# A change to a kernel

A Trainium2 kernel in Tile for eight cores. Each change is traced through the code before it is run; then its result is given, and at the end why.

## The inputs

From the reference program:

~~~python
D_MODEL = 1024
BATCH = 1
SEQ = 256
DEPTH = 1
RG_WIDTH = D_MODEL
RG_BLOCKS = 8
RG_CONV = 4
RG_C = 8.0
SG_WIDTH = D_MODEL
SG_GROUPS = 8
SG_CHUNK = 128
ATT_HEADS = 8
HEAD_DIM = D_MODEL // ATT_HEADS
ATT_WIDTH = ATT_HEADS * HEAD_DIM
MOBA_BLOCK = 256
MOBA_TOPK = 3
Q_CHUNK = 16
D_FF = 3 * D_MODEL
FFN_CONV = 3
LN_EPS = 1e-5
DEEPNORM_ALPHA = (2 * DEPTH) ** 0.25
DEEPNORM_BETA = (8 * DEPTH) ** -0.25
NEG = -1e30
IN_WIDTHS = (RG_WIDTH, RG_WIDTH, SG_WIDTH, SG_WIDTH, ATT_WIDTH, ATT_WIDTH, ATT_WIDTH,
             D_MODEL, D_MODEL, D_MODEL)
D_IN = sum(IN_WIDTHS)
IN_SPLITS = tuple(sum(IN_WIDTHS[:i]) for i in range(1, len(IN_WIDTHS)))
kernel_name = "hybrid_rglru_gmlp_moba_deepnorm"
_first_inputs = setup_float32
_narrow_inputs = setup_float32
~~~

The reference program's inputs, by name, type and shape, before any split over the cores:

~~~text
x: bfloat16 [1, 256, 1024]
w_in: bfloat16 [1, 1024, 10240]
conv_rg_w: bfloat16 [1, 4, 1024]
conv_rg_b: bfloat16 [1, 1024]
w_rgate: bfloat16 [1, 8, 128, 128]
b_rgate: bfloat16 [1, 1024]
w_igate: bfloat16 [1, 8, 128, 128]
b_igate: bfloat16 [1, 1024]
lru_lambda: bfloat16 [1, 1024]
sgu_ln_g: bfloat16 [1, 1024]
sgu_ln_b: bfloat16 [1, 1024]
w_spatial: bfloat16 [1, 8, 128, 128]
b_spatial: bfloat16 [1, 8, 128]
w_out: bfloat16 [1, 1024, 1024]
ln_mix_g: bfloat16 [1, 1024]
ln_mix_b: bfloat16 [1, 1024]
w_ffn_up: bfloat16 [1, 1024, 6144]
conv_ffn_w: bfloat16 [1, 3, 3072]
conv_ffn_b: bfloat16 [1, 3072]
w_ffn_down: bfloat16 [1, 3072, 1024]
ln_ffn_g: bfloat16 [1, 1024]
ln_ffn_b: bfloat16 [1, 1024]
~~~

## The kernel

This version passes the check below.

~~~python
from concourse import bass, mybir
F32 = mybir.dt.float32
BF = mybir.dt.bfloat16
ACT = mybir.ActivationFunctionType
OP = mybir.AluOpType
GROUPS = [list(range(8))]
ALPHA = 2.0 ** 0.25
EPS = 1e-5
SCALE = 128.0 ** -0.5
NEG = -1e30
SV, Q, K, AX, V, SU, AG, GA, GS, GM = 3, 4, 5, 0, 6, 2, 1, 7, 8, 9
LOAD_ORDER = (SV, AX, Q, K, V, SU, AG, GA, GS, GM)
def input_shard_spec():
    ax = ("core_a", "core_b", "hbm")
    return {
        "w_rgate": (None, ax, None, None),
        "w_igate": (None, ax, None, None),
        "w_spatial": (None, ax, None, None),
        "b_spatial": (None, ax, None),
        "conv_rg_w": (None, None, ax),
        "conv_rg_b": (None, ax),
        "b_rgate": (None, ax),
        "b_igate": (None, ax),
        "lru_lambda": (None, ax),
        "sgu_ln_g": (None, ax),
        "sgu_ln_b": (None, ax),
        "w_out": (None, None, ax),
        "conv_ffn_w": (None, None, ax),
        "conv_ffn_b": (None, ax),
        "w_ffn_down": (None, ax, None),
    }
def kernel(tc, ins, outs):
    nc = tc.nc
    E = mybir.EngineType
    with (
        tc.sbuf_pool(name="sb", bufs=1) as sb,
        tc.psum_pool(name="pp", bufs=1) as pp,
    ):
        def P(n, shape=(128, 512), dt=F32):
            return pp.tile(list(shape), dt, name=f"P{n}", tag=f"P{n}")
        def S(name, shape, dt=BF):
            return sb.tile(list(shape), dt, name=name, tag=name)
        stat_all = S("stat_all", [128, 8, 12], F32)
        mer_all = [S(f"mer_all{i}", [128, 8, 128]) for i in range(2)]
        z_all = [S("z_all0", [128, 8, 130]), S("z_all1", [128, 8, 128])]
        zst_all = [S(f"zst_all{i}", [128, 9, 2], F32) for i in range(2)]
        zr_all = S("zr_all", [128, 2, 128])
        rc = [S(f"rc{j}", [128, n]) for j, n in enumerate((1026, 514, 512))]
        fin_all = [S(f"fin_all{i}", [64, 8, 256]) for i in range(2)]
        with tc.collective(
            replica_groups=GROUPS,
            shared_outs=[t[:] for t in (stat_all, *mer_all, zr_all, *rc, *fin_all)]
            + [t[:, 0:8] for t in zst_all]
            + [t[:, :, 0:128] for t in z_all],
            sems=15,
        ) as cc:
            with tc.manual_schedule(engines={E.PE, E.Activation, E.DVE, E.Pool, E.SP}):
                body(tc, nc, ins, outs, cc, cc.sems, P, S, stat_all, mer_all, z_all, zst_all, zr_all, rc, fin_all)
def body(tc, nc, ins, outs, cc, sem, P, S, stat_all, mer_all, z_all, zst_all, zr_all, rc, fin_all):
    ins = {k: v[:] for k, v in ins.items()}
    ve, sc, gp, pe, sy = nc.vector, nc.scalar, nc.gpsimd, nc.tensor, nc.sync
    AXX = mybir.AxisListType.X
    def bcast(dst, src, s, pat, kind="repeat"):
        return cc.remote_dma_broadcast_einops(dst, src, remote_sem=s, **{kind: pat})
    x_sb = S("x_sb", [128, 2, 1024])
    xin = ins["x"][0].rearrange("(i p) c -> p i c", p=128)
    sy.dma_start(out=x_sb[:, 0], in_=xin[:, 0])
    sc.dma_start(out=x_sb[:, 1], in_=xin[:, 1])
    pid_s = sy.partition_id()
    win = ins["w_in"][0].rearrange("(k p) (g c) -> p k g c", p=128, g=10)
    w = {g: S(f"w{g}", [128, 8, 128]) for g in LOAD_ORDER}
    def after(inst, *earlier):
        for e in earlier:
            tc.add_manual_dep(inst.ins, e.ins.name, mybir.DependencyInfo(
                mybir.DependencyClass.Sync, mybir.DependencyReason.DATA), reason="load order")
    def load_w(g, *earlier):
        if g in LOAD_ORDER[-2:]:
            for ks in (slice(0, 6), slice(6, 8)):
                sy.dma_start(out=w[g][:, ks], in_=win[:, ks, g, bass.ds(pid_s * 128, 128)])
            return
        after(sy.dma_start(out=w[g][:], in_=win[:, :, g, bass.ds(pid_s * 128, 128)]), *earlier)
    vecA = S("vecA", [5, 128])
    vecB = S("vecB", [3, 128])
    vec2 = S("vec2", [30, 128])
    wri = S("wri", [128, 2, 128])
    sc.dma_start(out=vecA[4:5], in_=ins["lru_lambda"])
    sc.dma_start(out=vecA[0:4], in_=ins["conv_rg_w"][0])
    for g in LOAD_ORDER[:3]:
        load_w(g)
    wsrc = S("wsrc", [128, 512])
    ve.memset(wsrc[:], 0.0)
    ident = S("ident", [128, 128])
    ve.memset(ident[:], 1.0)
    gp.affine_select(out=ident[:], in_=ident[:], pattern=[[-1, 128]], compare_op=OP.is_equal,
                     fill=0.0, base=0, channel_multiplier=1)
    gp.dma_start(out=vecB[0:1, :], in_=ins["conv_rg_b"])
    gp.dma_start(out=vecB[1:2, :], in_=ins["b_rgate"])
    gp.dma_start(out=vecB[2:3, :], in_=ins["b_igate"])
    gp.dma_start(out=wri[:, 0], in_=ins["w_rgate"][0, 0])
    gp.dma_start(out=wri[:, 1], in_=ins["w_igate"][0, 0])
    cmask = S("cmask", [128, 128])
    ve.memset(cmask[:], 0.0)
    gp.affine_select(out=cmask[:], in_=cmask[:], pattern=[[-1, 128]], compare_op=OP.is_ge,
                     fill=NEG, base=0, channel_multiplier=1)
    triu = S("triu", [128, 128])
    ve.memset(triu[:], 1.0)
    gp.affine_select(out=triu[:], in_=triu[:], pattern=[[1, 128]], compare_op=OP.is_ge,
                     fill=0.0, base=0, channel_multiplier=-1)
    wsp = S("wsp", [128, 128])
    gp.dma_start(out=wsp[:], in_=ins["w_spatial"][0, 0])
    bs_row = S("bs_row", [1, 128])
    gp.dma_start(out=bs_row[:], in_=ins["b_spatial"][0])
    gp.dma_start(out=vec2[28:29, :], in_=ins["sgu_ln_g"])
    gp.dma_start(out=vec2[29:30, :], in_=ins["sgu_ln_b"])
    gp.dma_start(out=vec2[0:9, :], in_=ins["conv_ffn_w"][0].rearrange("t (m c) -> (t m) c", c=128))
    gp.dma_start(out=vec2[9:12, :], in_=ins["conv_ffn_b"].rearrange("o (m c) -> (o m) c", c=128))
    gp.dma_start(out=vec2[12:20, :], in_=ins["ln_mix_g"].rearrange("o (m c) -> (o m) c", c=128))
    gp.dma_start(out=vec2[20:28, :], in_=ins["ln_mix_b"].rearrange("o (m c) -> (o m) c", c=128))
    scr = S("scr", [128, 1], F32)
    one = S("one", [128, 1], F32)
    ve.memset(one[:], 0.5)
    def table(f):
        sc.activation(scr[:], one[:], f)
    table(ACT.Softplus)
    def warm(n, bank=7):
        ps = P(bank)
        for _ in range(n):
            pe.matmul(ps[:], wsrc[:, 0:128], wsrc[:], start=True, stop=True)
    warm(6)
    ones_r = S("ones_r", [1, 128])
    ve.memset(ones_r[:], 1.0)
    ones_m = S("ones_m", [128, 128])
    ve.memset(ones_m[:], 1.0)
    mhalf = S("mhalf", [128, 1], F32)
    ve.memset(mhalf[:], -0.5)
    xpad = S("xpad", [128, 259])
    ve.memset(xpad[:, 0:3], 0.0)
    hpad = S("hpad", [128, 3, 258])
    ve.memset(hpad[:, :, 0:2], 0.0)
    sel = S("sel", [128, 4, 16, 4])
    ve.memset(sel[:], 0.0)
    inv = S("inv", [128, 1])
    ve.memset(inv[:], 1.0 / 1024)
    epsc = S("epsc", [128, 1], F32)
    ve.memset(epsc[:], EPS)
    for i in range(2):
        ve.memset(zst_all[i][:, 8, 0:1], 0.0)
        ve.memset(zst_all[i][:, 8, 1:2], EPS)
    sbc = [S(f"sbc{g}", [128, 3, 128]) for g in range(2)]
    cm = [S(f"cm{i}", [128, 128]) for i in range(2)]
    for t in (*sbc, *cm):
        gp.memset(t[:], 0.0)
    pid_v = ve.partition_id()
    identf = S("identf", [128, 128], F32)
    ve.tensor_copy(identf[:], ident[:])
    s16 = S("s16", [128, 16])
    with nc.allow_low_precision("exact 0/1 sums"):
        ve.tensor_reduce(s16[:], ident[:].rearrange("p (r t) -> p t r", t=16), AXX, OP.add)
    for q in range(4):
        ve.tensor_copy(sel[:, q, :, q], s16[:])
    b16 = S("b16", [128, 16], F32)
    ve.tensor_reduce(b16[:], ident[:].rearrange("p (h t q) -> p t h q", h=2, q=4), mybir.AxisListType.XY, OP.add)
    blk = S("blk", [128, 2, 16, 4], mybir.dt.float32r)
    ve.tensor_scalar(blk[:].rearrange("p h t q -> p t h q"), b16[:].unsqueeze(2).unsqueeze(3).broadcast_to([128, 16, 2, 4]),
                     1.0 / 1024, None, OP.mult)
    selm = S("selm", [128, 2, 16, 4])
    ve.tensor_scalar(selm[:].rearrange("p h t q -> p t h q"), s16[:].unsqueeze(2).unsqueeze(3).broadcast_to([128, 16, 2, 4]),
                     -1.0 / 1024, None, OP.mult)
    selo = S("selo", [128, 8, 16], F32)
    ve.tensor_copy(selo[:], identf[:, bass.ds(pid_v * 16, 16)].unsqueeze(1).broadcast_to([128, 8, 16]))
    selh = S("selh", [128, 2, 16, 4])
    for h in range(2):
        ve.tensor_copy(selh[:, h], ident[:].rearrange("p (q h t) -> p h t q", q=4, h=2)[:, h])
    oneh8 = S("oneh8", [8, 8, 16])
    ve.tensor_copy(oneh8[:], ident[0:8, 0:8].unsqueeze(2).broadcast_to([8, 8, 16]))
    oneh = S("oneh", [8, 2, 16, 4])
    ve.tensor_copy(oneh[:].rearrange("p h t q -> p h q t"),
                   ident[0:8, 0:8].rearrange("p (q h) -> p h q", h=2).unsqueeze(3).broadcast_to([8, 2, 4, 16]))
    xT = S("xT", [128, 8, 256])
    for i in range(2):
        tp = P(i, [128, 8, 128], BF)
        for k in range(8):
            pe.transpose(tp[:, k], x_sb[:, i, k * 128:(k + 1) * 128], ident[:])
        xt_done = ve.tensor_copy(xT[:, 0:4, i * 128:(i + 1) * 128], tp[:, 0:4])
        sc.copy(xT[:, 4:8, i * 128:(i + 1) * 128], tp[:, 4:8])
    load_w(LOAD_ORDER[3], xt_done)
    load_w(LOAD_ORDER[4])
    row8 = S("row8", [8, 4, 128])
    for n, nm in enumerate(("ln_mix_g", "ln_mix_b", "ln_ffn_g", "ln_ffn_b")):
        sy.dma_start(out=row8[:, n], in_=ins[nm].rearrange("o (r c) -> (o r) c", r=8))
    vA = P(2, [128, 6], BF)
    pe.transpose(vA[:, 0:5], vecA[:], ident[0:5, 0:5])
    vca = S("vca", [128, 5], F32)
    ve.tensor_copy(vca[:], vA[:, 0:5])
    sp = S("sp", [128, 1], F32)
    sc.activation(sp[:], vca[:, 4:5], ACT.Softplus, scale=-1.0)
    table(ACT.Gelu_apprx_tanh)
    sp4 = S("sp4", [128, 2], F32)
    ve.tensor_scalar(sp4[:, 0:1], sp[:], 4.0, None, OP.mult)
    ve.tensor_scalar(sp4[:, 1:2], sp[:], -4.0, None, OP.mult)
    dg = S("dg", [128, 4, 128])
    for k in range(4):
        ve.tensor_scalar(dg[:, k], ident[:], vca[:, k:k + 1], None, OP.mult)
    def proj(g, bank):
        ps = P(bank, [128, 256])
        for k in range(8):
            pe.matmul(ps[:], w[g][:, k], xT[:, k], start=(k == 0), stop=(k == 7))
        return ps
    def proj_tok(g, bank):
        ps = P(bank, [128, 2, 128])
        for i in range(2):
            for k in range(8):
                pe.matmul(ps[:, i], xT[:, k, i * 128:(i + 1) * 128], w[g][:, k], start=(k == 0), stop=(k == 7))
        return ps
    svps = proj_tok(SV, 6)
    sv = S("sv", [128, 2, 128], F32)
    sc.activation(sv[:], svps[:], ACT.Gelu_apprx_tanh)
    table(ACT.Exp)
    stat = S("stat", [128, 12], F32)
    for i in range(2):
        st_done = ve.bn_stats(stat[:, i * 6:(i + 1) * 6], sv[:, i])
    for g in LOAD_ORDER[5:]:
        load_w(g, *((st_done,) if g == LOAD_ORDER[5] else ()))
    inc = bcast(stat_all[:], stat[:], sem[0], "R p f -> S p R f")
    cc.wait_inc(sem[0], inc, acquire=[stat_all[:]])
    warm(2)
    ps = proj(AX, 4)
    ve.tensor_copy(xpad[:, 3:259], ps[:])
    vB = P(2, [128, 4], BF)
    pe.transpose(vB[:, 0:3], vecB[:], ident[0:3, 0:3])
    warm(1)
    cps = P(5, [128, 256])
    for k in range(4):
        pe.matmul(cps[:], dg[:, k], xpad[:, k:k + 256], start=(k == 0), stop=(k == 3))
    vcb = S("vcb", [128, 3], F32)
    ve.tensor_copy(vcb[:], vB[:, 0:3])
    xc = S("xc", [128, 256])
    ve.tensor_scalar(xc[:], cps[:], vcb[:, 0:1], None, OP.add)
    hb = S("hb", [128, 2], F32)
    ve.tensor_scalar(hb[:], vcb[:, 1:3], 0.5, None, OP.mult)
    ps = proj(Q, 0)
    qT = S("qT", [128, 256])
    sc.mul(qT[:], ps[:], SCALE)
    rg = P(6, [128, 2, 256])
    for j in range(2):
        pe.matmul(rg[:, j], wri[:, j], xc[:], start=True, stop=True)
    th = S("th", [128, 2, 256], F32)
    for j in range(2):
        sc.activation(th[:, j], rg[:, j], ACT.Tanh, bias=hb[:, j:j + 1], scale=0.5)
    a_t = S("a_t", [128, 256], F32)
    sc.activation(a_t[:], th[:, 0], ACT.Exp, bias=sp4[:, 1:2], scale=sp4[:, 1:2])
    tz = S("tz", [128, 256], F32)
    sc.activation(tz[:], th[:, 0], ACT.Tanh, bias=sp4[:, 0:1], scale=sp4[:, 0:1])
    wps = P(2, [128, 128], BF)
    pe.transpose(wps[:], wsp[:], ident[:])
    wT = S("wT", [128, 128])
    ve.tensor_mul(wT[:], wps[:], triu[:])
    ax_own = S("ax_own", [128, 256], F32)
    ve.tensor_scalar(ax_own[:].unsqueeze(1), xT[:, bass.ds(pid_v, 1), :], ALPHA, None, OP.mult)
    ps = proj(K, 1)
    kT = S("kT", [128, 256])
    ve.tensor_copy(kT[:], ps[:])
    ix = S("ix", [128, 256], F32)
    ve.scalar_tensor_tensor(ix[:], th[:, 1], 1.0, xc[:], OP.add, OP.mult)
    rps = P(3, [128, 2, 128])
    pe.matmul(rps[:, 0], ones_m[:], wT[:], start=True, stop=True)
    pe.matmul(rps[:, 1], ones_r[:], bs_row[:], start=True, stop=True)
    lgs = []
    for i in range(2):
        n = 128 * (i + 1)
        lg = P((2, 4)[i], [128, 256])
        pe.matmul(lg[:, n - 128:n], ident[:], cmask[:], start=True, stop=False, skip_group_check=True)
        lgs.append(lg)
    for i in range(2):
        n = 128 * (i + 1)
        if i:
            pe.matmul(lgs[i][:, 0:128], qT[:, 128:256], kT[:, 0:128], start=False, stop=False, skip_group_check=True)
        pe.matmul(lgs[i][:, n - 128:n], qT[:, i * 128:(i + 1) * 128], kT[:, n - 128:n], start=False, stop=True,
                  skip_group_check=True)
    nmax = S("nmax", [128, 2], F32)
    rsum = S("rsum", [128, 2], F32)
    rinv = S("rinv", [128, 2], F32)
    p = [S(f"p{i}", [128, 128 * (i + 1)]) for i in range(2)]
    pn = [S(f"pn{i}", [128, 128 * (i + 1)]) for i in range(2)]
    asq = S("asq", [128, 256], F32)
    om = S("om", [128, 256], F32)
    for i in range(2):
        n = 128 * (i + 1)
        ve.tensor_reduce(nmax[:, i:i + 1], lgs[i][:, 0:n], AXX, OP.max, negate=True)
        if i == 0:
            ve.tensor_mul(asq[:], a_t[:], a_t[:])
        else:
            ve.scalar_tensor_tensor(om[:], asq[:], 1.0, tz[:], OP.add, OP.mult)
        sc.activation(p[i][:], lgs[i][:, 0:n], ACT.Exp, bias=nmax[:, i:i + 1], accum_out=rsum[:, i:i + 1])
        if i == 0:
            bsb = S("bsb", [128, 128], F32)
            sc.copy(bsb[:], rps[:, 1])
    sq = S("sq", [128, 256], F32)
    table(ACT.Sqrt)
    sc.activation(sq[:], om[:], ACT.Sqrt)
    table(ACT.Gelu_apprx_tanh)
    mv = S("mv", [128, 2, 2], F32)
    sview = stat_all[:].rearrange("p r (i s) -> p i r s", i=2)
    for i in range(2):
        ve.bn_aggr(mv[:, i], sview[:, i])
    ve.tensor_scalar(mv[:, :, 1], mv[:, :, 1], EPS, None, OP.add)
    rs = S("rs", [128, 2], F32)
    gp.tensor_tensor(rs[:], mv[:, :, 1], mhalf[:].broadcast_to([128, 2]), OP.pow)
    for i in range(2):
        ve.reciprocal(rinv[:, i:i + 1], rsum[:, i:i + 1])
        ve.tensor_scalar(pn[i][:], p[i][:], rinv[:, i:i + 1], None, OP.mult)
    ps = proj_tok(V, 5)
    v_sb = S("v_sb", [128, 2, 128])
    ve.tensor_copy(v_sb[:], ps[:])
    supS = proj(SU, 0)
    su = S("su", [128, 256])
    sc.activation(su[:], supS[:], ACT.Gelu_apprx_tanh)
    tps = P(1, [128, 3, 128], BF)
    pT = S("pT", [128, 3, 128])
    for blkno, (i, j) in enumerate(((0, 0), (1, 0), (1, 1))):
        pe.transpose(tps[:, blkno], pn[i][:, j * 128:(j + 1) * 128], ident[:])
    ve.tensor_copy(pT[:], tps[:])
    vn = S("vn", [128, 2, 128])
    for i in range(2):
        ve.tensor_scalar(vn[:, i], sv[:, i], mv[:, i, 0:1], rs[:, i:i + 1], OP.subtract, OP.mult)
    u_t = S("u_t", [128, 256], F32)
    ve.tensor_mul(u_t[:], sq[:], ix[:])
    h_t = S("h_t", [128, 256], F32)
    ve.tensor_tensor_scan(h_t[:], a_t[:], u_t[:], 0.0, OP.mult, OP.add)
    vps2 = P(4, [128, 30], BF)
    pe.transpose(vps2[:], vec2[:], ident[0:30, 0:30])
    vc2 = S("vc2", [128, 30], F32)
    ve.tensor_copy(vc2[:], vps2[:])
    agps = proj(AG, 7)
    ga = S("ga", [128, 256])
    sc.activation(ga[:], agps[:], ACT.Gelu_apprx_tanh)
    rsb = S("rsb", [128, 128], F32)
    ve.scalar_tensor_tensor(rsb[:], rps[:, 0], vc2[:, 29:30], bsb[:], OP.mult, OP.add)
    yps = P(2, [128, 256])
    pe.matmul(yps[:, 0:128], v_sb[:, 0], pT[:, 0], start=True, stop=True)
    pe.matmul(yps[:, 128:256], v_sb[:, 0], pT[:, 1], start=True, stop=False)
    pe.matmul(yps[:, 128:256], v_sb[:, 1], pT[:, 2], start=False, stop=True)
    sps = P(6, [128, 256])
    for i in range(2):
        pe.matmul(sps[:, i * 128:(i + 1) * 128], vn[:, i], wT[:], start=True, stop=True)
    ym = S("ym", [128, 256])
    sc.copy(ym[:], yps[:])
    ya = S("ya", [128, 256])
    ve.scalar_tensor_tensor(ya[:], h_t[:], 0.5, ga[:], OP.mult, OP.mult)
    ys = S("ys", [128, 2, 128])
    for i in range(2):
        ve.scalar_tensor_tensor(ys[:, i], sps[:, i * 128:(i + 1) * 128], vc2[:, 28:29], rsb[:], OP.mult, OP.add)
    gaps = proj(GA, 1)
    tgA = S("tgA", [128, 256])
    sc.activation(tgA[:], gaps[:], ACT.Tanh, scale=0.5)
    mA = S("mA", [128, 256])
    ve.scalar_tensor_tensor(mA[:], tgA[:], 1.0, ya[:], OP.add, OP.mult)
    ys2 = S("ys2", [128, 256])
    ve.tensor_mul(ys2[:], ys[:].rearrange("p i c -> p (i c)"), su[:])
    may = S("may", [128, 256])
    ve.tensor_add(may[:], mA[:], ym[:])
    gsps = proj(GS, 4)
    tgS = S("tgS", [128, 256])
    sc.activation(tgS[:], gsps[:], ACT.Tanh, scale=0.5)
    mS = S("mS", [128, 256])
    ve.scalar_tensor_tensor(mS[:], tgS[:], 1.0, ys2[:], OP.add, OP.mult)
    m01 = S("m01", [128, 256])
    ve.tensor_add(m01[:], may[:], mS[:])
    half = lambda t, i: t[:, i * 128:(i + 1) * 128]
    tgM = S("tgM", [128, 256])
    mM = S("mM", [128, 256])
    mer = S("mer", [128, 256])
    incs = []
    gmps = [P((0, 3)[i], [128, 128]) for i in range(2)]
    for ks in (range(0, 6), range(6, 8)):
        for i in range(2):
            for k in ks:
                pe.matmul(gmps[i][:], w[GM][:, k], xT[:, k, i * 128:(i + 1) * 128], start=(k == 0), stop=(k == 7))
    for i in range(2):
        sc.activation(half(tgM, i), gmps[i][:], ACT.Tanh, scale=0.5)
        ve.tensor_mul(half(mM, i), half(tgM, i), half(ym, i))
        mer_done = ve.tensor_add(half(mer, i), half(m01, i), half(mM, i))
        incs.append(bcast(mer_all[i][:], half(mer, i), sem[1 + i], "R p f -> S p R f"))
    for i in range(2):
        cc.wait_inc(sem[1 + i], incs[i], acquire=[mer_all[i][:]])
    rows = {}
    rmix = P(5, [128, 2, 128])
    pe.matmul(rmix[:], oneh8[:].rearrange("p r t -> p (r t)"), row8[:, 0:2], start=True, stop=True)
    rffn = P(6, [128, 2, 128])
    pe.matmul(rffn[:], oneh[:].rearrange("p h t q -> p (h t q)"), row8[:, 2:4], start=True, stop=True)
    wo = S("wo", [128, 8, 128])
    sy.dma_start(out=wo[:], in_=ins["w_out"][0].rearrange("(k p) c -> p k c", p=128))
    wup = S("wup", [128, 2, 8, 384])
    wupd = ins["w_ffn_up"][0].rearrange("(k p) (g c) -> p g k c", p=128, g=2)
    def load_up(g, k, *earlier):
        after(sy.dma_start(out=wup[:, g, k:k + 2], in_=wupd[:, g, k:k + 2, bass.ds(pid_s * 384, 384)]), *earlier)
    for k in (0, 2, 4):
        load_up(0, k)
    load_up(0, 6, mer_done)
    load_up(1, 0)
    for ps, n, nm, f in ((rmix, 0, "ln_mix_g", 1.0), (rmix, 1, "ln_mix_b", ALPHA),
                         (rffn, 0, "ln_ffn_g", 1.0), (rffn, 1, "ln_ffn_b", 1.0)):
        rows[nm] = S("row_" + nm, [128, 128], F32)
        sc.mul(rows[nm][:], ps[:, n], f)
    dgf = S("dgf", [128, 3, 128])
    for t in range(3):
        sc.activation(dgf[:, t], ident[:], ACT.Copy, scale=vc2[:, 3 * t + 2:3 * t + 3])
    ve.tensor_copy(z_all[0][:, :, 128], vc2[:, 12:20])
    ve.tensor_copy(z_all[0][:, :, 129], vc2[:, 20:28])
    g_own = S("g_own", [128, 2], F32)
    ve.tensor_copy(g_own[:, 0:1], vc2[:, bass.ds(pid_v + 12, 1)])
    ve.tensor_scalar(g_own[:, 1:2], g_own[:, 0:1], 0.5, None, OP.mult)
    axg = S("axg", [128, 256], F32)
    ve.tensor_scalar(axg[:], ax_own[:], g_own[:, 0:1], None, OP.mult)
    warm(5)
    mps = [P(i, [128, 128]) for i in range(2)]
    for i in range(2):
        for k in range(8):
            pe.matmul(mps[i][:], wo[:, k], mer_all[i][:, k], start=(k == 0), stop=(k == 7))
    z = S("z", [128, 256])
    gz = S("gz", [128, 256])
    zsq = S("zsq", [128, 256])
    zst = S("zst", [128, 2, 2], F32)
    incz = [0, 0]
    incs = [0, 0]
    warm(3)
    for i in range(2):
        z_done = ve.scalar_tensor_tensor(half(gz, i), mps[i][:], g_own[:, 1:2], half(axg, i), OP.mult, OP.add)
        incz[i] = bcast(z_all[i][:, :, 0:128], half(gz, i), sem[3 + i], "R p f -> S p R f")
        ve.scalar_tensor_tensor(half(z, i), mps[i][:], 0.5, half(ax_own, i), OP.mult, OP.add)
        ve.tensor_mul(half(zsq, i), half(z, i), half(z, i))
        zps = P(2 + i, [128, 2])
        for j, t in enumerate((z, zsq)):
            pe.matmul(zps[:, j:j + 1], half(t, i), inv[:], start=True, stop=True)
        sc.copy(zst[:, i], zps[:])
    zrow = S("zrow", [128, 2, 128])
    ztp = P(4, [128, 2, 128], BF)
    for i in range(2):
        pe.transpose(ztp[:, i], half(gz, i), ident[:])
    sc.copy(zrow[:], ztp[:])
    for i in range(2):
        incs[i] = bcast(zst_all[i][:, 0:8], zst[:, i], sem[9 + i], "R p f -> S p R f")
    inczr = bcast(zr_all[:], zrow[:], sem[11], "R (S t) i c -> S (R t) i c", kind="rearrange")
    load_up(1, 2, z_done)
    load_up(1, 4)
    load_up(1, 6)
    wd = S("wd", [128, 3, 1024])
    wx = S("wx", [128, 3, 129])
    wt = S("wt", [128, 2, 512], F32)
    ws = S("ws", [128, 1], F32)
    wjunk = S("wjunk", [128, 1024])
    sy.dma_start(out=wd[:], in_=ins["w_ffn_down"][0].rearrange("(k p) c -> p k c", p=128))
    cc.wait_inc(sem[3], incz[0], acquire=[z_all[0][:, :, 0:128]])
    cc.wait_inc(sem[9], incs[0], acquire=[zst_all[0][:, 0:8]])
    cc.wait_inc(sem[4], incz[1], acquire=[z_all[1][:]])
    cc.wait_inc(sem[10], incs[1], acquire=[zst_all[1][:, 0:8]])
    cols = (130, 128)
    G = [P(2 * i, [128, 3, cols[i]]) for i in range(2)]
    U = [None] * 2
    fold = [S(f"fold{g}", [128, 3, 128]) for g in range(2)]
    def up(g, i, mis=range(3), ks=range(8)):
        if g and mis[0] == 0:
            U[i] = P(2 * i + 1, [128, 3, cols[i]])
        for mi in mis:
            for k in ks:
                pe.matmul((G, U)[g][i][:, mi], wup[:, g, k, mi * 128:(mi + 1) * 128], z_all[i][:, k],
                          start=(mi == 0 and k == 0), stop=False, skip_group_check=True)
    def rows_a(g):
        ve.tensor_copy(sbc[g][:, :, 0:2], (G, U)[g][0][:, :, 128:130])
    def rows_b(g):
        rp = P(5 + 2 * g, [128, 3, 128], BF)
        for mi in range(3):
            pe.transpose(rp[:, mi], sbc[g][:, mi], ident[:])
        sc.copy(fold[g][:], rp[:])
    mr = S("mr", [128, 2, 128])
    rstd = S("rstd", [128, 2, 128], F32)
    def close(g, i):
        for mi in range(3):
            pe.matmul((G, U)[g][i][:, mi, 0:128], fold[g][:, mi], mr[:, i], start=False, stop=True,
                      skip_group_check=True)
    sm = S("sm", [128, 2, 2], F32)
    nr = S("nr", [128, 2, 2], F32)
    var = S("var", [128, 2, 1], F32)
    cr = S("cr", [128, 2, 128], F32)
    def stats_a(i):
        ve.tensor_reduce(sm[:, i], zst_all[i][:].rearrange("p r s -> p s r"), AXX, OP.add)
        ve.scalar_tensor_tensor(var[:, i], sm[:, i, 0:1], sm[:, i, 0:1], sm[:, i, 1:2], OP.mult, OP.subtract, reverse1=True)
        gp.tensor_tensor(nr[:, i, 1:2], var[:, i], mhalf[:], OP.pow)
        ve.tensor_scalar(nr[:, i, 0:1], sm[:, i, 0:1], -1.0, None, OP.mult)
        ve.tensor_copy(cm[i][:, 0:1], nr[:, i, 0:1])
    def stats_b(i):
        ve.tensor_copy(cr[:, i], nr[:, i, 1:2].broadcast_to([128, 128]))
        ve.tensor_mul(cm[i][:, 1:2], var[:, i], nr[:, i, 1:2])
    def stats_c(i):
        bp = P(7, [128, 128])
        pe.matmul(bp[:], cr[:, i], identf[:], start=True, stop=True)
        bm = P(4, [128, 128])
        pe.matmul(bm[:], cm[i][:], ident[:], start=True, stop=True)
        ve.tensor_copy(rstd[:, i], bp[:])
        sc.copy(mr[:, i], bm[:])
    yos = S("yo", [128, 2, 128])
    ysum = S("ysum", [128, 2], F32)
    ysb = S("ysb", [128, 2])
    ost = S("ost", [128, 2, 2], F32)
    yt = S("yt", [128, 2, 128], F32)
    osp = [None]
    def own_p():
        osp[0] = P(6, [128, 2, 2])
        pe.matmul(osp[0][:], selo[:].rearrange("p r t -> p (r t)"), nr[:], start=True, stop=True)
    def own_a():
        cc.wait_inc(sem[11], inczr, acquire=[zr_all[:]])
        ve.tensor_copy(ost[:], osp[0][:])
        ve.tensor_scalar(ost[:, :, 1], ost[:, :, 1], ALPHA, None, OP.mult)
    def own_b(i):
        own_b1(i)
        own_b2(i)
    def own_b1(i):
        ve.scalar_tensor_tensor(yt[:, i], rows["ln_mix_g"][:], ost[:, i, 0:1], zr_all[:, i], OP.mult, OP.add)
    def own_b2(i):
        ve.scalar_tensor_tensor(yos[:, i], yt[:, i], ost[:, i, 1:2], rows["ln_mix_b"][:], OP.mult, OP.add,
                                accum_out=ysum[:, i:i + 1])
    def sum_wd_a():
        gp.tensor_tensor(wt[:], wd[:, 0:2, 0:512], wd[:, 0:2, 512:1024], OP.add)
        for n in (256, 128):
            gp.tensor_tensor(wt[:, :, 0:n], wt[:, :, 0:n], wt[:, :, n:2 * n], OP.add)
    def sum_wd_b():
        sc.activation(wjunk[:], wd[:, 2], ACT.Copy, accum_out=ws[:])
    def sum_wd_c():
        ve.tensor_copy(wx[:, :, 0:128], wd[:, :, 896:1024])
    def sum_wd_d():
        with nc.allow_low_precision("column of the weights"):
            ve.tensor_reduce(wx[:, 0:2, 128], wt[:, :, 0:128], AXX, OP.add)
        ve.tensor_copy(wx[:, 2, 128:129], ws[:])
    act = S("act", [128, 3, 2, 128])
    ge = S("ge", [128, 2, 3, 128])
    rb = lambda i: rstd[:, i].unsqueeze(1).broadcast_to([128, 3, 128])
    def pad(i):
        ve.tensor_mul(hpad[:, :, 2 + i * 128:130 + i * 128], G[i][:, :, 0:128], rb(i))
    ct = S("ct", [128, 2, 3, 128], F32)
    cvp = [None] * 2
    def tap0(i, mi):
        sc.activation(ct[:, i, mi], hpad[:, mi, i * 128:i * 128 + 128], ACT.Copy, scale=vc2[:, mi:mi + 1])
    def taps(i, mi):
        if mi == 2:
            cvp[i] = P(4, [128, 128])
            for t in range(3):
                pe.matmul(cvp[i][:], dgf[:, t], hpad[:, mi, t + i * 128:t + i * 128 + 128], start=(t == 0), stop=(t == 2))
            return
        for t in (1, 2):
            ve.scalar_tensor_tensor(
                ct[:, i, mi], hpad[:, mi, t + i * 128:t + i * 128 + 128], vc2[:, t * 3 + mi:t * 3 + mi + 1],
                ct[:, i, mi], OP.mult, OP.add)
    def gelu(i, mi):
        sc.activation(ge[:, i, mi], cvp[i][:] if mi == 2 else ct[:, i, mi], ACT.Gelu_apprx_tanh, bias=vc2[:, 9 + mi:10 + mi])
    def mul_up(i):
        for mi in (2, 0, 1):
            ve.tensor_mul(act[:, mi, i], U[i][:, mi, 0:128], ge[:, i, mi])
    up(0, 0)
    stats_a(0)
    stats_a(1)
    rows_a(0)
    stats_b(0)
    up(0, 1, (0,))
    rows_b(0)
    stats_b(1)
    sum_wd_a()
    stats_c(0)
    up(0, 1, (1,))
    stats_c(1)
    close(0, 0)
    pad(0)
    up(0, 1, (2,))
    close(0, 1)
    own_p()
    pad(1)
    up(1, 0, (0,))
    taps(0, 2)
    up(1, 0, (1, 2))
    for i in range(2):
        for mi in (0, 1):
            tap0(i, mi)
    taps(0, 0)
    taps(0, 1)
    gelu(0, 2)
    gelu(0, 0)
    taps(1, 0)
    gelu(0, 1)
    sum_wd_b()
    sum_wd_c()
    rows_a(1)
    up(1, 1, (0,))
    taps(1, 2)
    rows_b(1)
    taps(1, 1)
    own_a()
    own_b(0)
    up(1, 1, (1,))
    for mi in (2, 0, 1):
        gelu(1, mi)
    up(1, 1, (2,), range(0, 4))
    close(1, 0)
    table(ACT.Sqrt)
    mul_up(0)
    sum_wd_d()
    up(1, 1, (2,), range(4, 8))
    close(1, 1)
    ve.tensor_copy(ysb[:, 0:1], ysum[:, 0:1])
    mul_up(1)
    part = [S(f"part{j}", [128, n]) for j, n in enumerate((1026, 514, 512))]
    for j, n in ((0, 1025), (1, 513)):
        gp.memset(part[j][:, n:n + 1], 0.0)
    incs = [None] * 3
    def send(j):
        sm_ = sem[(5, 6, 12)[j]]
        incs[j] = bcast(rc[j][:], part[j][:], sm_, "R (S t) c -> S (R t) c", kind="rearrange")
    def down(i, b, j, c0, kk, q0, n, eng):
        last = kk == 1 and q0 + n == 4 and n == 1
        ps = P(b, [128, n * 128 + last])
        for mi in (2, 0, 1):
            o = (2 * q0 + kk) * 128
            if last:
                rhs = wx[:, mi]
            else:
                rhs = wd[:, mi].rearrange("p (q k c) -> p k q c", q=4, k=2)[:, kk, q0:q0 + n]
            pe.matmul(ps[:], act[:, mi, i], rhs, start=(mi == 2), stop=(mi == 1))
        o = part[j][:, c0:c0 + n * 128 + last]
        if eng is ve:
            ve.tensor_scalar(o, ps[:], nr[:, i, 1:2], None, OP.mult)
        else:
            sc.activation(o, ps[:], ACT.Copy, scale=nr[:, i, 1:2])
    down(0, 0, 0, 0, 0, 0, 4, sc)
    down(0, 1, 0, 512, 1, 0, 3, ve)
    down(0, 6, 0, 896, 1, 3, 1, sc)
    send(0)
    own_b1(1)
    down(1, 2, 1, 0, 1, 0, 3, sc)
    down(1, 3, 1, 384, 1, 3, 1, ve)
    own_b2(1)
    send(1)
    down(1, 7, 2, 0, 0, 0, 2, sc)
    down(1, 6, 2, 256, 0, 2, 1, ve)
    down(1, 4, 2, 384, 0, 3, 1, sc)
    ve.tensor_copy(ysb[:, 1:2], ysum[:, 1:2])
    send(2)
    od = outs[0][0].rearrange("(i r t) (q c) -> i (t q) r c", i=2, r=8, q=4)
    fos = [None] * 2
    finc = [[], []]
    sdv = [S(f"sdv{i}", [128, 1], F32) for i in range(2)]
    nm = [S(f"nm{i}", [128, 1], F32) for i in range(2)]
    ssq = [S(f"ssq{i}", [128, 1], mybir.dt.float32r) for i in range(2)]
    n2 = [S(f"n2{i}", [128, 128], F32) for i in range(2)]
    fin = [S(f"fin{i}", [128, 128]) for i in range(2)]
    m2 = P(5, [128, 2, 2])
    m2s = [m2[:, i] for i in range(2)]
    def moments(i):
        pe.matmul(m2s[i][:, 0:1], selm[:].rearrange("p h t q -> p (h t q)"), ysb[:, i:i + 1],
                  start=(i == 0), stop=False, skip_group_check=True)
    def arrive(j):
        cc.wait_inc(sem[(5, 6, 12)[j]], incs[j], acquire=[rc[j][:]])
    def mean(i):
        c = (1024, 512)[i]
        pe.matmul(m2s[i][:, 0:1], selm[:].rearrange("p h t q -> p (h t q)"), rc[i][:, c:c + 1],
                  start=False, stop=True, skip_group_check=True)
        ve.tensor_copy(nm[i][:], m2s[i][:, 0:1])
    def gather(i, j, c0, h):
        if fos[i] is None:
            fos[i] = P((0, 4)[i], [128, 128])
        o = fos[i][h * 64:(h + 1) * 64]
        for q in range(4):
            pe.matmul(o, sel[:, q].rearrange("p t q -> p (t q)"), rc[j][:, c0 + q * 128:c0 + q * 128 + 128],
                      start=(q == 0), stop=False, tile_position=(0, 64 * h), skip_group_check=True)
        pe.matmul(o, selh[:, h].rearrange("p t q -> p (t q)"), yos[:, i], start=False, stop=True,
                  tile_position=(0, 64 * h), skip_group_check=True)
    def norm_a(i):
        fsq = S(f"fsq{i}", [128, 128])
        with nc.allow_low_precision("sum of squares rounded for the PE"):
            sc.activation(fsq[:], fos[i][:], ACT.Square, bias=nm[i][:], accum_out=ssq[i][:])
    def norm_b(i):
        pe.matmul(m2s[i][:, 1:2], blk[:].rearrange("p h t q -> p (h t q)"), ssq[i][:], start=False, stop=True,
                  skip_group_check=True)
        sc.activation(sdv[i][:], m2s[i][:, 1:2], ACT.Sqrt, bias=epsc[:])
    def norm_c(i):
        ve.scalar_tensor_tensor(n2[i][:], fos[i][:], nm[i][:], rows["ln_ffn_g"][:], OP.add, OP.mult)
    def norm_d(i):
        ve.reciprocal(sdv[i][:], sdv[i][:])
        ve.scalar_tensor_tensor(fin[i][:], n2[i][:], sdv[i][:], rows["ln_ffn_b"][:], OP.mult, OP.add)
        for j in range(2):
            o = fin_all[i][j * 32:(j + 1) * 32]
            sm_ = sem[(7, 8, 13, 14)[2 * i + j]]
            inc = 0
            for h in range(2):
                p0 = h * 64 + j * 32
                inc += bcast(o[:, :, h * 128:(h + 1) * 128], fin[i][p0:p0 + 32], sm_, "R p f -> S p R f")
            finc[i].append((sm_, inc, o))
    moments(0)
    moments(1)
    arrive(0)
    mean(0)
    gather(0, 0, 0, 0)
    gather(0, 0, 512, 1)
    norm_a(0)
    arrive(1)
    mean(1)
    gather(1, 1, 0, 1)
    norm_b(0)
    norm_c(0)
    arrive(2)
    gather(1, 2, 0, 0)
    norm_a(1)
    norm_b(1)
    norm_d(0)
    norm_c(1)
    norm_d(1)
    for i in range(2):
        for j, (sm_, inc, o) in enumerate(finc[i]):
            cc.wait_inc(sm_, inc, acquire=[o])
            (sc if j else sy).dma_start(out=od[i][j * 32:(j + 1) * 32], in_=o)
~~~

## The check

Each version is built for the chip and then run in the instruction-level simulator with its race detector on. The run must end, and the outputs must be finite and agree with the reference within bounds. A version can fail by a data race, a semaphore race, a deadlock, NaN or inf, wrong values, a read of memory that it has not written, or a refusal by the build. The simulator fills memory that was never written with NaN and refuses most reads of bytes that still belong to an earlier tile. Tile gives a tile its slot at its first write; tiles of one tag take their slots in the order in which the code first writes them, while other ready work may be reordered; a deadlock over slots is found when the kernel is built.

## Change 1, to the kernel above

~~~diff
--- before.py
+++ after.py
@@ -1,5 +1,6 @@
 from concourse import bass, mybir
 F32 = mybir.dt.float32
+F32R = mybir.dt.float32r
 BF = mybir.dt.bfloat16
 ACT = mybir.ActivationFunctionType
 OP = mybir.AluOpType
@@ -153,6 +154,8 @@
     pid_v = ve.partition_id()
     identf = S("identf", [128, 128], F32)
     ve.tensor_copy(identf[:], ident[:])
+    identr = S("identr", [128, 128], F32R)
+    ve.tensor_copy(identr[:], ident[:])
     s16 = S("s16", [128, 16])
     with nc.allow_low_precision("exact 0/1 sums"):
         ve.tensor_reduce(s16[:], ident[:].rearrange("p (r t) -> p t r", t=16), AXX, OP.add)
@@ -160,7 +163,7 @@
         ve.tensor_copy(sel[:, q, :, q], s16[:])
     b16 = S("b16", [128, 16], F32)
     ve.tensor_reduce(b16[:], ident[:].rearrange("p (h t q) -> p t h q", h=2, q=4), mybir.AxisListType.XY, OP.add)
-    blk = S("blk", [128, 2, 16, 4], mybir.dt.float32r)
+    blk = S("blk", [128, 2, 16, 4], F32R)
     ve.tensor_scalar(blk[:].rearrange("p h t q -> p t h q"), b16[:].unsqueeze(2).unsqueeze(3).broadcast_to([128, 16, 2, 4]),
                      1.0 / 1024, None, OP.mult)
     selm = S("selm", [128, 2, 16, 4])
@@ -447,8 +450,8 @@
     wd = S("wd", [128, 3, 1024])
     wx = S("wx", [128, 3, 129])
     wt = S("wt", [128, 2, 512], F32)
-    ws = S("ws", [128, 1], F32)
-    wjunk = S("wjunk", [128, 1024])
+    ws = S("ws", [128, 2], F32)
+    wjunk = S("wjunk", [128, 512])
     sy.dma_start(out=wd[:], in_=ins["w_ffn_down"][0].rearrange("(k p) c -> p k c", p=128))
     cc.wait_inc(sem[3], incz[0], acquire=[z_all[0][:, :, 0:128]])
     cc.wait_inc(sem[9], incs[0], acquire=[zst_all[0][:, 0:8]])
@@ -481,7 +484,7 @@
     sm = S("sm", [128, 2, 2], F32)
     nr = S("nr", [128, 2, 2], F32)
     var = S("var", [128, 2, 1], F32)
-    cr = S("cr", [128, 2, 128], F32)
+    cr = S("cr", [128, 2, 128], F32R)
     def stats_a(i):
         ve.tensor_reduce(sm[:, i], zst_all[i][:].rearrange("p r s -> p s r"), AXX, OP.add)
         ve.scalar_tensor_tensor(var[:, i], sm[:, i, 0:1], sm[:, i, 0:1], sm[:, i, 1:2], OP.mult, OP.subtract, reverse1=True)
@@ -493,7 +496,7 @@
         ve.tensor_mul(cm[i][:, 1:2], var[:, i], nr[:, i, 1:2])
     def stats_c(i):
         bp = P(7, [128, 128])
-        pe.matmul(bp[:], cr[:, i], identf[:], start=True, stop=True)
+        pe.matmul(bp[:], cr[:, i], identr[:], start=True, stop=True)
         bm = P(4, [128, 128])
         pe.matmul(bm[:], cm[i][:], ident[:], start=True, stop=True)
         ve.tensor_copy(rstd[:, i], bp[:])
@@ -523,14 +526,14 @@
         gp.tensor_tensor(wt[:], wd[:, 0:2, 0:512], wd[:, 0:2, 512:1024], OP.add)
         for n in (256, 128):
             gp.tensor_tensor(wt[:, :, 0:n], wt[:, :, 0:n], wt[:, :, n:2 * n], OP.add)
-    def sum_wd_b():
-        sc.activation(wjunk[:], wd[:, 2], ACT.Copy, accum_out=ws[:])
+    def sum_wd_b(n):
+        sc.activation(wjunk[:], wd[:, 2, n * 512:n * 512 + 512], ACT.Copy, accum_out=ws[:, n:n + 1])
     def sum_wd_c():
         ve.tensor_copy(wx[:, :, 0:128], wd[:, :, 896:1024])
     def sum_wd_d():
         with nc.allow_low_precision("column of the weights"):
             ve.tensor_reduce(wx[:, 0:2, 128], wt[:, :, 0:128], AXX, OP.add)
-        ve.tensor_copy(wx[:, 2, 128:129], ws[:])
+        ve.tensor_tensor(wx[:, 2, 128:129], ws[:, 0:1], ws[:, 1:2], OP.add)
     act = S("act", [128, 3, 2, 128])
     ge = S("ge", [128, 2, 3, 128])
     rb = lambda i: rstd[:, i].unsqueeze(1).broadcast_to([128, 3, 128])
@@ -547,9 +550,11 @@
                 pe.matmul(cvp[i][:], dgf[:, t], hpad[:, mi, t + i * 128:t + i * 128 + 128], start=(t == 0), stop=(t == 2))
             return
         for t in (1, 2):
-            ve.scalar_tensor_tensor(
-                ct[:, i, mi], hpad[:, mi, t + i * 128:t + i * 128 + 128], vc2[:, t * 3 + mi:t * 3 + mi + 1],
-                ct[:, i, mi], OP.mult, OP.add)
+            tap(i, mi, t)
+    def tap(i, mi, t):
+        ve.scalar_tensor_tensor(
+            ct[:, i, mi], hpad[:, mi, t + i * 128:t + i * 128 + 128], vc2[:, t * 3 + mi:t * 3 + mi + 1],
+            ct[:, i, mi], OP.mult, OP.add)
     def gelu(i, mi):
         sc.activation(ge[:, i, mi], cvp[i][:] if mi == 2 else ct[:, i, mi], ACT.Gelu_apprx_tanh, bias=vc2[:, 9 + mi:10 + mi])
     def mul_up(i):
@@ -583,14 +588,17 @@
     taps(0, 1)
     gelu(0, 2)
     gelu(0, 0)
-    taps(1, 0)
+    tap(1, 0, 1)
     gelu(0, 1)
-    sum_wd_b()
+    sum_wd_b(0)
+    rows_a(1)
+    tap(1, 0, 2)
     sum_wd_c()
-    rows_a(1)
-    up(1, 1, (0,))
+    up(1, 1, (0,), range(0, 4))
+    rows_b(1)
+    up(1, 1, (0,), range(4, 8))
     taps(1, 2)
-    rows_b(1)
+    sum_wd_b(1)
     taps(1, 1)
     own_a()
     own_b(0)
@@ -647,7 +655,7 @@
     finc = [[], []]
     sdv = [S(f"sdv{i}", [128, 1], F32) for i in range(2)]
     nm = [S(f"nm{i}", [128, 1], F32) for i in range(2)]
-    ssq = [S(f"ssq{i}", [128, 1], mybir.dt.float32r) for i in range(2)]
+    ssq = [S(f"ssq{i}", [128, 1], F32R) for i in range(2)]
     n2 = [S(f"n2{i}", [128, 128], F32) for i in range(2)]
     fin = [S(f"fin{i}", [128, 128]) for i in range(2)]
     m2 = P(5, [128, 2, 2])
~~~

### Trace

1. The hunks, in order.
- `F32R` is named; used by `blk`, `ssq`, `cr`, `identr`.
- `identr` is new: [128,128] F32R, 512 bytes per partition, written by a DVE copy from `ident`.
- `blk` gets the same dtype under the new name.
- `ws` goes from [128,1] to [128,2]; `wjunk` goes from 1024 to 512 bf16.
- `cr` goes from F32 to F32R; the `bp` matmul in bank P7 takes `identr`.
- `sum_wd_b(n)` handles half a row; `sum_wd_d` adds two columns.
- `tap(i, mi, t)` is split out of `taps`.
- The call sequence changes: `rows_a(1)` and `rows_b(1)` move up, `up(1, 1, (0,))` becomes two calls with `range(0, 4)` and `range(4, 8)`, and `sum_wd_b` becomes two calls. Banks touched: P1 (`U[0]`, read), P3 (`U[1]`), P7 (`rp`), P4 (`cvp[1]`).
- `ssq` gets the same dtype under the new name.

2. `identr`: who writes it, and is the matmul legal? `ve.tensor_copy(identr[:], ident[:])` stands after the `affine_select` on `ident`, and Tile tracks the dependency. `cr[:, i]` is written by `ve.tensor_copy(cr[:, i], nr[:, i, 1:2].broadcast_to([128, 128]))`, so a DVE copy produces the F32R data. Both operands of `pe.matmul(bp[:], cr[:, i], identr[:], ...)` have the same 4-byte dtype, sit in SBUF on 128 partitions, and give 128 fp32 output columns in P7. A product with an identity picks one value per output, so only rounding of `rstd` can change. The pair `blk` and `ssq` already feeds F32R operands to a matmul. `identf` stays alive for `selo`. The size of the F32R rounding is something the Trainium skill does not say; a large error is unlikely.

3. `ws` and `wjunk`: n=0 reads `wd[:, 2, 0:512]` into `ws[:, 0:1]`, n=1 reads `wd[:, 2, 512:1024]` into `ws[:, 1:2]`. Together they cover 1024 columns. `wjunk[:]` has 512 columns and is rewritten by the same Activation queue; nothing reads it. `ve.tensor_tensor(wx[:, 2, 128:129], ws[:, 0:1], ws[:, 1:2], OP.add)` has two SBUF inputs, both starting at partition 0, so the vector page's two-quadrant hang does not apply. Both `sum_wd_b` calls precede `sum_wd_d`. SBUF shrinks by about 500 bytes.

4. `tap`: `taps(1, 0)` ran t=1 then t=2 on `ct[:, 1, 0]`. Now `tap(1, 0, 1)` and `tap(1, 0, 2)` run with `rows_a(1)` between them. `tap0(1, 0)` was issued earlier. Both taps precede `gelu(1, 0)`. Order and operands match.

5. `rows_a(1)` moved up: it reads `U[0][:, :, 128:130]`. `U[0]` is P1, filled by `up(1, 0, (0,))` and `up(1, 0, (1, 2))`, both above it on PE. `sbc[1]` columns 2 to 127 were zeroed at the start. Complete data is read.

6. `rows_b(1)` moved up: it takes `P(7)`. The previous P7 tile is `bp` of `stats_c(1)`, read last by `ve.tensor_copy(rstd[:, i], bp[:])`, long before. Can PE, DVE and Activation block each other? PE's transposes wait for `rows_a(1)`; DVE's `rows_a(1)` waits for `U[0]`; the copy to `fold[1]` waits for the transposes and stands after `sum_wd_b(0)`, which needs only `wd`. No edge returns, so there is no cycle here. `taps(1, 2)` takes P4 after `gelu(0, 2)` reads `cvp[0]`; also acyclic.

7. The split `up`. Its head is `if g and mis[0] == 0:` then `U[i] = P(2 * i + 1, [128, 3, cols[i]])`. Does the second half make a second tile? First call `up(1, 1, (0,), range(0, 4))`: g=1, mis[0]=0, so `U[1]` = P(3), [128,3,128], 1536 bytes of one bank. It writes columns 0..127 with k=0 (start=True), then k=1, 2, 3 (start=False). `rows_b(1)` follows. Second call `up(1, 1, (0,), range(4, 8))`: g=1 and mis[0]=0 again. The condition does not look at `ks`, so `P(3, ...)` is called again and `U[1]` is rebound to a new tile. The older split `up(1, 1, (2,), range(0, 4))` has mis[0]=2 and skips the allocation; that is why it never met this.

8. What does the new tile contain? Tag P3 sits in a pool with `bufs=1`, so the second tile gets the same slot at its first write, once the first tile is released. The first tile's accessors are only the four matmuls on PE, so the release can be met and no slot deadlock follows. The first write into the new tile is k=4 with `start=(mi == 0 and k == 0)`, which is False. No matmul ever has start=True on this tile: k runs 4, 5, 6, 7 for mi=0, then mi=1 and mi=2 are also False.

9. Is a start=False first write harmless? By the Trainium skill's PSUM page, a matmul without `first_mm` adds where the has_written bit is set and overwrites where it is clear. In columns 0..127 the bits were set by k=0..3 of the first tile, so k=4 must read the old value and add to it. Those bytes belong to the earlier P3 tile; the new one has written none of them. On silicon the same bank would hold the partial sum of k=0..3, and the numbers could even come out right. The simulator, however, follows the written bits and refuses a read of bytes that still belong to an earlier tile, and an accumulation on a set bit is such a read. In columns 128..383 the bits are clear after k=0's bank-wide clear, so mi=1 and mi=2 would begin by overwriting.

10. Could another mechanism come first? `skip_group_check=True` switches off the group check, so a refusal for the missing start is not indicated. All P3 writes in question are on PE, in order, so no race between engines appears. If the simulator did not count accumulation as a read, the values would be complete; if the new tile cleared the bits instead, k=0..3 of mi=0 would be lost and the values wrong. The printed rule favours the refusal.

11. Remaining places: `close(1, 1)`, `mul_up(1)` and `down(1, 3, ...)` all use the second tile or follow it, and add no fault of their own.

12. Weighing: the F32R move, the halved sum and the moved rows all close. The second `P(3)` inside `up` is reached on every schedule, at k=4 of mi=0, and accumulates onto bytes of the earlier tile. The forecast is a refused read of another tile's data; wrong values rank next, and a pass by the coincidence of addresses after that.

Verdict before the run: it reads memory that it has not written, or goes out of bounds (chance of passing: 13 in 100).

### Result

The version read memory that it had not written, or went out of bounds.

~~~text
concourse.bass_interp.WorkerFailure: Worker process crashed during simulation: 1 (exit code 1), 2 (exit code 1), 3 (exit code 1), 4 (exit code 1), 5 (exit code 1), 6 (exit code 1), 7 (exit code 1), 8 (exit code 1)
Worker 1 raised RuntimeError: Attempt to read data for psum tensor P3_825 (id: 50) accessed memory that's potentially conflicting with
- P3_815 (line 41, id: 48)
(The other workers' errors are in this exception's `raised`, and on stderr.)
~~~

## Trying a fix

Steps 7 to 9 found this fault. In the message P3_815 is the tile from `up(1, 1, (0,), range(0, 4))` and P3_825 the one from the `range(4, 8)` call, whose k=4 matmul accumulates onto P3_815's bytes. The allocation must run once, at the call that contains k=0.

~~~diff
--- before.py
+++ after.py
@@ -463,5 +463,5 @@
     fold = [S(f"fold{g}", [128, 3, 128]) for g in range(2)]
     def up(g, i, mis=range(3), ks=range(8)):
-        if g and mis[0] == 0:
+        if g and mis[0] == 0 and ks[0] == 0:
             U[i] = P(2 * i + 1, [128, 3, cols[i]])
         for mi in mis:
~~~

With `ks[0] == 0` the second half keeps `U[1]`, so k=4 to 7 of mi=0 add to the sums of k=0 to 3 in one tile, and mi=1 and mi=2 overwrite on clear bits. The default `range(8)` still allocates for `up(1, 0, (0,))`. No space is added. What remains is a fault hidden so far: F32R rounding of `rstd`, or the dtype rules of the `bp` matmul; both look mild. Chance of passing: 88 in 100.

The patched version was refused by the build.

~~~text
(Matmult: I-965)Source Kernel "test_kernel:timed_kernel"File "kernel.py",line 687 [INTERNAL_ERROR] [NCC_IXCG864] ISA check failed - Please open a support ticket at https:/issues/new. You may also be able to obtain more information using the 'XLA_IR_DEBUG' and 'XLA_HLO_DEBUG' environment variables.
~~~

### A second try, on top of the first

The first fault is gone; the build now refuses another. Counting from the last hunk's `finc` at 655, line 687 is `norm_b`'s matmul of `blk` and `ssq[i]`, not `bp`'s. The change gives these tiles only a new name for the same dtype, so its operands' form is that of the passing kernel. What it moves is addresses: `identr` adds 512 bytes and `wjunk` loses 1024. The message names no field; likely the float32r form with a one-column moving operand needs a start that `ssq` now misses. The repair can free this matmul from float32r's rules. Plain F32 for both operands does so.

~~~diff
--- before.py
+++ after.py
@@ -164,5 +164,5 @@
     b16 = S("b16", [128, 16], F32)
     ve.tensor_reduce(b16[:], ident[:].rearrange("p (h t q) -> p t h q", h=2, q=4), mybir.AxisListType.XY, OP.add)
-    blk = S("blk", [128, 2, 16, 4], F32R)
+    blk = S("blk", [128, 2, 16, 4], F32)
     ve.tensor_scalar(blk[:].rearrange("p h t q -> p t h q"), b16[:].unsqueeze(2).unsqueeze(3).broadcast_to([128, 16, 2, 4]),
                      1.0 / 1024, None, OP.mult)
@@ -656,5 +656,5 @@
     sdv = [S(f"sdv{i}", [128, 1], F32) for i in range(2)]
     nm = [S(f"nm{i}", [128, 1], F32) for i in range(2)]
-    ssq = [S(f"ssq{i}", [128, 1], F32R) for i in range(2)]
+    ssq = [S(f"ssq{i}", [128, 1], F32) for i in range(2)]
     n2 = [S(f"n2{i}", [128, 128], F32) for i in range(2)]
     fin = [S(f"fin{i}", [128, 128]) for i in range(2)]
~~~

F32 operands already feed `own_p`'s matmul of `selo` and `nr`, so that form builds. Both tiles keep 4 bytes per element, so no address moves, and the sum of squares loses no precision. `m2` keeps its flags: column 1 is still clear when `norm_b` first writes it. `cr` and `identr` stay F32R with 128 columns. The risk is that the build objects to those next, or that the refusal has a cause outside the operand dtype. Chance of passing: 80 in 100.

The patched version passed the check.

The pass confirms that one `U[1]` tile and F32 operands in `norm_b` suffice; the patched version was not run on a chip. The `ks[0] == 0` test cures the first fault. The F32 dtypes cure the refusal and take `blk` and `ssq` out of float32r, while `cr` and `identr` keep it. That the start of `ssq` was at fault remains a guess: no run moved an address alone. No printed line asks for another repair.

## Why change 1 failed

The condition `if g and mis[0] == 0:` ignores `ks`, so it allocates once for each part of a split k range. The Trainium skill's PSUM page has a matmul without `first_mm` add where the bit is set; in a new tile, that means adding to an earlier tile's bytes. Before the change `up(1, 1, (0,))` ran once over all eight k, which protected the condition.

Once that was mended, the build refused a second thing, the float32r matmul of `blk` and `ssq[i]` in `norm_b`. It passes in the kernel before the change with the same dtype, shapes and flags. With F32 for both operands and no tile resized, it passes again. So the refusal is tied to the float32r form in this patched version. Which rule of that form was broken, a start address or another, is not shown.

On a chip (not run) the second `P(3, ...)` would likely do no harm. Tag P3 has one slot, no instruction between the two calls writes that bank, and the PSUM page has matmuls complete in program order, so k=4 would add to the right partial sum. To that fault only the checker objects; the second one is the build's own refusal.

The trace in hindsight. The forecast was right about the first fault. Step 7 decided it by finding the second allocation, and steps 8 and 9 carried it to the refused accumulation at k=4. The result settles step 10's doubt: the simulator does count accumulation onto set bits as a read. The sizes of the SBUF tiles change by 512 + 4 - 1024 = -508 bytes per partition, before any padding.

Step 2 took the `blk` and `ssq` pair as precedent for float32r, and step 12 closed the F32R move. Neither asked whether that pair would still build after the change, and after the first try it did not. The rounding that step 2 left open is settled by the patched version: it keeps `cr` and `identr` in F32R, and its outputs agree with the reference within bounds.

To carry over. When a call that allocates a PSUM tile is split over its k range, check that the allocation condition is false on every call after the first; otherwise a start=False matmul writes into a new tile that nothing has started, and adds to an earlier tile's bytes where the has_written bit is set. And when a kernel is changed, do not take a float32r matmul as safe because it built in the earlier version.
